# A change to a kernel

A Trainium2 kernel in Tile for eight cores. Each change is traced through the code before it is run; then its result is given, and at the end why.

## The reference

~~~python
import math
import jax, jax.numpy as jnp
from jax import lax
import numpy as np
D_MODEL = 1024
BATCH = 1
SEQ = 256
DEPTH = 2
RET_HEADS = 4
RET_QK_DIM = D_MODEL // RET_HEADS
RET_V_DIM = 2 * RET_QK_DIM
RET_QK_TOTAL = RET_HEADS * RET_QK_DIM
RET_V_TOTAL = RET_HEADS * RET_V_DIM
RET_IN_COLS = 2 * RET_QK_TOTAL + 2 * RET_V_TOTAL
RET_CHUNK = 128
ROPE_BASE = 10000.0
CONV_WIDTH = 3
D_FF = 7 * D_MODEL // 2
N_EXPERTS = 8
TOP_K = 2
NORM_EPS = 1e-6
kernel_name = "hybrid_retention_shortconv_moe"
def _rmsnorm(x, g):
    xf = x.astype(jnp.float32)
    y = xf * lax.rsqrt(jnp.mean(xf * xf, axis=-1, keepdims=True) + NORM_EPS)
    return (y * g.astype(jnp.float32)).astype(x.dtype)
def _rotary(t, pos):
    d = t.shape[-1]
    inv_freq = ROPE_BASE ** (-jnp.arange(0, d, 2, dtype=jnp.float32) / d)
    ang = pos[:, None] * inv_freq[None, :]
    cos = jnp.cos(ang)[None, :, None, :]
    sin = jnp.sin(ang)[None, :, None, :]
    t1, t2 = t[..., : d // 2], t[..., d // 2:]
    return jnp.concatenate([t1 * cos - t2 * sin, t1 * sin + t2 * cos], axis=-1)
def _retention(xn, w_in, w_out):
    b, s, _ = xn.shape
    proj = (xn @ w_in).astype(jnp.float32)
    q = proj[..., :RET_QK_TOTAL].reshape(b, s, RET_HEADS, RET_QK_DIM)
    k = proj[..., RET_QK_TOTAL:2 * RET_QK_TOTAL].reshape(b, s, RET_HEADS, RET_QK_DIM)
    v = proj[..., 2 * RET_QK_TOTAL:2 * RET_QK_TOTAL + RET_V_TOTAL].reshape(b, s, RET_HEADS, RET_V_DIM)
    g = proj[..., 2 * RET_QK_TOTAL + RET_V_TOTAL:]
    pos = jnp.arange(s, dtype=jnp.float32)
    q = _rotary(q, pos)
    k = _rotary(k, pos) * (RET_QK_DIM ** -0.5)
    nc = s // RET_CHUNK
    def to_chunks(t):
        return t.reshape(b, nc, RET_CHUNK, RET_HEADS, t.shape[-1]).transpose(1, 0, 3, 2, 4)
    qc, kc, vc = to_chunks(q), to_chunks(k), to_chunks(v)
    log_gamma = jnp.log(1.0 - 2.0 ** (-5.0 - jnp.arange(RET_HEADS, dtype=jnp.float32)))
    idx = jnp.arange(RET_CHUNK, dtype=jnp.float32)
    diff = idx[:, None] - idx[None, :]
    causal = diff >= 0
    intra_decay = jnp.where(causal[None], jnp.exp(jnp.where(causal, diff, 0.0)[None] * log_gamma[:, None, None]), 0.0)
    q_decay = jnp.exp((idx[None, :] + 1.0) * log_gamma[:, None])
    k_decay = jnp.exp((RET_CHUNK - 1.0 - idx[None, :]) * log_gamma[:, None])
    chunk_decay = jnp.exp(RET_CHUNK * log_gamma)
    def step(state, inp):
        q_i, k_i, v_i = inp
        scores = jnp.einsum('bhid,bhjd->bhij', q_i, k_i) * intra_decay[None]
        inner = jnp.einsum('bhij,bhje->bhie', scores, v_i)
        cross = jnp.einsum('bhid,bhde->bhie', q_i * q_decay[None, :, :, None], state)
        new_state = state * chunk_decay[None, :, None, None] + jnp.einsum(
            'bhjd,bhje->bhde', k_i * k_decay[None, :, :, None], v_i)
        return new_state, inner + cross
    state0 = jnp.zeros((b, RET_HEADS, RET_QK_DIM, RET_V_DIM), jnp.float32)
    _, o = lax.scan(step, state0, (qc, kc, vc))
    o = o.transpose(1, 0, 3, 2, 4).reshape(b, s, RET_HEADS, RET_V_DIM)
    o = o * lax.rsqrt(jnp.mean(o * o, axis=-1, keepdims=True) + NORM_EPS)
    o = jax.nn.silu(g) * o.reshape(b, s, RET_V_TOTAL)
    return o.astype(xn.dtype) @ w_out
def _short_conv(xn, w_in, w_conv, w_out):
    s = xn.shape[1]
    proj = xn @ w_in
    gate_b = proj[..., :D_MODEL]
    gate_c = proj[..., D_MODEL:2 * D_MODEL]
    h = proj[..., 2 * D_MODEL:]
    u = (gate_c * h).astype(jnp.float32)
    u_pad = jnp.pad(u, ((0, 0), (CONV_WIDTH - 1, 0), (0, 0)))
    wc = w_conv.astype(jnp.float32)
    y = sum(wc[j][None, None, :] * u_pad[:, j:j + s, :] for j in range(CONV_WIDTH))
    y = gate_b.astype(jnp.float32) * y
    return y.astype(xn.dtype) @ w_out
def _swiglu(xn, w_gate, w_up, w_down):
    return (jax.nn.silu(xn @ w_gate) * (xn @ w_up)) @ w_down
def _moe_swiglu(xn, w_router, w_gate_e, w_up_e, w_down_e):
    b, s, d = xn.shape
    t = xn.reshape(b * s, d)
    logits = (t @ w_router).astype(jnp.float32)
    top_vals, top_idx = lax.top_k(logits, TOP_K)
    top_w = jax.nn.softmax(top_vals, axis=-1)
    gates = jnp.sum(jax.nn.one_hot(top_idx, N_EXPERTS, dtype=jnp.float32) * top_w[..., None], axis=1)
    out = jnp.zeros((b * s, d), jnp.float32)
    for e in range(N_EXPERTS):
        h = jax.nn.silu(t @ w_gate_e[e]) * (t @ w_up_e[e])
        out = out + gates[:, e:e + 1] * (h @ w_down_e[e]).astype(jnp.float32)
    return out.astype(xn.dtype).reshape(b, s, d)
def setup_float32(seed: int = 0) -> dict:
    key = jax.random.key(0)
    ks = jax.random.split(key, 24)
    def w(k, shape, fan_in):
        return jax.random.normal(k, shape, jnp.float32) * (fan_in ** -0.5)
    def gain(k):
        return 1.0 + 0.02 * jax.random.normal(k, (D_MODEL,), jnp.float32)
    return {
        "x": jax.random.normal(ks[0], (BATCH, SEQ, D_MODEL), jnp.float32),
        "norm_mix0": gain(ks[1]),
        "ret_w_in": w(ks[2], (D_MODEL, RET_IN_COLS), D_MODEL),
        "ret_w_out": w(ks[3], (RET_V_TOTAL, D_MODEL), RET_V_TOTAL),
        "norm_ffn0": gain(ks[4]),
        "ffn_w_gate": w(ks[5], (D_MODEL, D_FF), D_MODEL),
        "ffn_w_up": w(ks[6], (D_MODEL, D_FF), D_MODEL),
        "ffn_w_down": w(ks[7], (D_FF, D_MODEL), D_FF),
        "norm_mix1": gain(ks[8]),
        "conv_w_in": w(ks[9], (D_MODEL, 3 * D_MODEL), D_MODEL),
        "conv_w": w(ks[10], (CONV_WIDTH, D_MODEL), CONV_WIDTH),
        "conv_w_out": w(ks[11], (D_MODEL, D_MODEL), D_MODEL),
        "norm_ffn1": gain(ks[12]),
        "moe_router": w(ks[13], (D_MODEL, N_EXPERTS), D_MODEL),
        "moe_w_gate": w(ks[14], (N_EXPERTS, D_MODEL, D_FF), D_MODEL),
        "moe_w_up": w(ks[15], (N_EXPERTS, D_MODEL, D_FF), D_MODEL),
        "moe_w_down": w(ks[16], (N_EXPERTS, D_FF, D_MODEL), D_FF),
        "norm_final": gain(ks[17]),
    }
def reference_float32(x, norm_mix0, ret_w_in, ret_w_out, norm_ffn0, ffn_w_gate, ffn_w_up, ffn_w_down,
              norm_mix1, conv_w_in, conv_w, conv_w_out, norm_ffn1, moe_router, moe_w_gate,
              moe_w_up, moe_w_down, norm_final):
    mixer_params = [(norm_mix0, ret_w_in, ret_w_out), (norm_mix1, conv_w_in, conv_w, conv_w_out)]
    ffn_params = [(norm_ffn0, ffn_w_gate, ffn_w_up, ffn_w_down),
                  (norm_ffn1, moe_router, moe_w_gate, moe_w_up, moe_w_down)]
    h = x
    for i in range(DEPTH):
        mp = mixer_params[i]
        if i % 2 == 0:
            h = h + _retention(_rmsnorm(h, mp[0]), mp[1], mp[2])
        else:
            h = h + _short_conv(_rmsnorm(h, mp[0]), mp[1], mp[2], mp[3])
        fp = ffn_params[i]
        if i % 2 == 0:
            h = h + _swiglu(_rmsnorm(h, fp[0]), fp[1], fp[2], fp[3])
        else:
            h = h + _moe_swiglu(_rmsnorm(h, fp[0]), fp[1], fp[2], fp[3], fp[4])
    return _rmsnorm(h, norm_final)
_drawn_inputs = setup_float32
def setup_float32(seed=0):
    import zlib
    import numpy as np
    out = dict(_drawn_inputs(seed))
    spreads = {}
    factors = {}
    for name, (base, spread) in spreads.items():
        noise = np.random.default_rng([zlib.crc32(name.encode()), seed]).standard_normal(out[name].shape)
        drawn = base * np.exp(spread * noise) if base else spread * noise
        out[name] = __import__('jax').numpy.asarray(drawn.astype(out[name].dtype))
    for name, factor in factors.items():
        out[name] = (out[name] * factor).astype(out[name].dtype)
    return out
def setup_inputs():
    return {k: jnp.asarray(v).astype(jnp.bfloat16) for k, v in setup_float32(0).items()}
def reference(**inputs):
    out = reference_float32(**{k: v.astype(jnp.float32) for k, v in inputs.items()})
    return jax.tree.map(lambda v: v.astype(jnp.bfloat16), out)
~~~

## The kernel

This version passes the check below. Parts that the changes do not touch are left out, as marked.

~~~python
import numpy as np
import ml_dtypes
from concourse import mybir
import concourse.bass as bass
BF = mybir.dt.bfloat16
HF = mybir.dt.float16
F32 = mybir.dt.float32
I32 = mybir.dt.int32
U32 = mybir.dt.uint32
ALU = mybir.AluOpType
ACT = mybir.ActivationFunctionType
AX = mybir.AxisListType
CORES = ("core_a", "core_b", "hbm")
EPS = 1e-6
SYNC = mybir.DependencyInfo(mybir.DependencyClass.Sync, mybir.DependencyReason.DATA)
D = 1024
FF = 3584
def input_shard_spec():
    return {
        "ret_w_out": (CORES, None),
        "norm_ffn0": (CORES,),
        "ffn_w_gate": (None, CORES),
# ... lines 23 to 51 left out
def kernel(tc, ins, outs):
    nc = tc.nc
    tabs = [nc.inline_tensor(t, name=f"tab{i}") for i, t in enumerate(_tables())]
    with tc.sbuf_pool(name="persist", bufs=1) as P, tc.sbuf_pool(name="big", bufs=1) as BP:
        bufs = [
            P.tile([128, 2, 8, 128], HF, name="rX"),
            P.tile([128, 2, 8, 128], HF, name="gX"),
            P.tile([128, 8, 2, 128], BF, name="h3all"),
            P.tile([8, 256], BF, name="ssr"),
            P.tile([8, 256], F32, name="ss1"),
            P.tile([8, 256], F32, name="ss2"),
            P.tile([128, 8, 18], F32, name="lgr"),
# ... lines 64 to 67 left out
def _body(tc, ins, out, cc, P, BP, bufs, tabs):
    nc = tc.nc
    V, S, G, T, Y = nc.vector, nc.scalar, nc.gpsimd, nc.tensor, nc.sync
    x = ins["x"]
    sems = list(cc.sems)
    rX, gX, h3all, ssr, ss1, ss2, lgr = bufs
    rope_d, dec_d, hot_d, sel_d = tabs
    def quarters(t):
        v = t[:].rearrange("p a b c -> p (a b c)").bitcast(BF)
        return [v[:, q * 512:(q + 1) * 512].rearrange("p (r f) -> p r f", r=8) for q in range(4)]
    mr, fin = quarters(rX), quarters(gX)
    WGU = 16384
    E0 = 7 * WGU
    R4, R5, R6 = 4 * WGU, 5 * WGU, 6 * WGU
    place = {
        "wq": E0, "wro": E0 + 16384, "wfg": E0 + 20480, "wfd": E0 + 34816, "wci": E0 + 43008, "wco": E0 + 49152,
        "t1": R6, "t2": R6 + 2048, "xn": R4, "sg": R6 + 6144, "qk": R6 + 8192, "diag": R6 + 10240,
        "junk": R6 + 13312,
        "x_sb": R5, "xT": R5 + 4096, "v": R5 + 8192, "osq": R5 + 9216, "aT": R5 + 10240, "orb": R5 + 11264,
        "rope": R5 + 12288, "dec": R5 + 13312, "sT": R5 + 13824, "orow": R5 + 14592, "xo": R5 + 15104,
        "tg": E0 + 1024, "ts": E0 + 3072, "hh": E0 + 5120, "rg1": E0, "inv1": E0 + 7168, "rb1": E0 + 8192,
        "r2": E0 + 9216, "cg": E0 + 10240, "u": E0 + 11264, "yv": E0 + 12320, "yb": E0 + 13344, "yT": E0 + 14368,
        "h3s": E0 + 14880, "lgs": E0 + 15392,
        "xTo": E0 + 13344, "rg0": R6 + 4096, "inv0": R6 + 5120, "f1": R6 + 12288, "rtmp": E0 + 15488, "gfr": R4 + 4096, "hT": E0, "wd0": E0 + 16384, "wd1": E0 + 30720, "wd2": 0, "wd3": WGU, "hgf": E0 + 45056, "yt": E0 + 49152,
    }
    def sb(shape, dt, name, bufs=1, tag=None):
        if name in place:
            return BP.tile(shape, dt, name=name, offset=place[name], tag=name, bufs=bufs)
        return P.tile(shape, dt, name=name, tag=tag or name, bufs=bufs)
    def xch(dst, src, **kw):
        sem = sems.pop(0)
        inc = cc.remote_dma_broadcast_einops(dst, src, remote_sem=sem, **kw)
        cc.wait_inc(sem, inc, acquire=[dst])
    def a2a(dst, src):
        xch(dst, src, rearrange="R P S F -> S P R F")
    def ag(dst, src):
        xch(dst, src, repeat="R p f -> S p R f")
    def ag_rows(dst, src):
        xch(dst, src, repeat="R p f -> S (R p) f")
    queue = []
    def ld(dst, src, w=6):
        i = Y.dma_start(out=dst, in_=src)
        if len(queue) >= w:
            tc.add_manual_dep(i.ins, queue[-w].name, SYNC, reason="bounded prefetch queue")
        queue.append(i.ins)
    x_src = x[0].rearrange("(h p) d -> p h d", p=128)
    x_sb = sb([128, 2, 1024], BF, "x_sb")
# ... lines 115 to 117 left out
        Y.dma_start(out=x_sb[:, h, :], in_=x_src[:, h, :])
    S.dma_start(out=gl0[:], in_=ins["norm_mix0"].rearrange("(k p) -> k p", p=128))
    wro = sb([128, 2, 1024], BF, "wro")
    Y.dma_start(out=wro[:, 0, :], in_=ins["ret_w_out"][0:128, :])
    pid = Y.partition_id()
    hd = pid // 2
    wq = sb([128, 8, 1024], BF, "wq")
    win = ins["ret_w_in"].rearrange("(k p) c -> p k c", p=128)
    rope = sb([128, 2, 256], HF, "rope")
    dec = sb([128, 256], HF, "dec")
    sel = sb([8, 128], BF, "sel")
    xo = sb([128, 2, 128], BF, "xo")
    wfg = sb([128, 8, 896], BF, "wfg")
    wfd = sb([112, 4, 1024], BF, "wfd")
    wci = sb([128, 8, 384], BF, "wci")
    wco = sb([128, 1024], BF, "wco")
    rtr = sb([128, 8], BF, "rtr")
    hot = sb([128, 16], F32, "hot")
    gfr = sb([1, 1024], BF, "gfr")
    offs = [1024 + hd * 256, hd * 256, 2048 + pid * 256, 4096 + pid * 256]
    for j, o in enumerate(offs):
        for kh in range(2):
            Y.dma_start(out=wq[:, kh * 4:kh * 4 + 4, j * 256:(j + 1) * 256], in_=win[:, kh * 4:kh * 4 + 4, bass.ds(o, 256)])
        if j == 0:
            Y.dma_start(out=rope[:], in_=rope_d[:, :].rearrange("p (a b) -> p a b", a=2))
        if j == 1:
            Y.dma_start(out=dec[:], in_=dec_d[bass.ds(pid * 128, 128), :])
    Y.dma_start(out=wro[:, 1, :], in_=ins["ret_w_out"][128:256, :])
    Y.dma_start(out=sel[:], in_=sel_d[bass.ds(pid * 8, 8), :])
    Y.dma_start(out=xo[:], in_=x_src[:, :, bass.ds(pid * 128, 128)])
    gsrc = ins["ffn_w_gate"].rearrange("(k p) c -> p k c", p=128)
    usrc = ins["ffn_w_up"].rearrange("(k p) c -> p k c", p=128)
    for k in range(0, 8, 2):
        ld(wfg[:, k:k + 2, 0:448], gsrc[:, k:k + 2, :], 4)
# ... lines 152 to 164 left out
    def load_gu(c):
        t = BP.tile([128, 8, 2, 512], BF, name=f"wgu{c}", offset=c * WGU, tag=f"wgu{c}")
        wgu.append(t)
        for k in range(8):
            ld(t[:, k, 0, :], wgs[:, k, c * 512:(c + 1) * 512])
            ld(t[:, k, 1, :], wus[:, k, c * 512:(c + 1) * 512])
    for c in range(4):
        load_gu(c)
    ident = sb([128, 128], BF, "ident")
# ... lines 174 to 177 left out
    ones = sb([128, 128], BF, "ones")
# ... lines 179 to 182 left out
    zer = sb([128, 512], BF, "zer")
    V.memset(zer[:], 0.0)
    G.memset(identf[:], 0.0)
    G.affine_select(out=identf[:], in_=identf[:], compare_op=ALU.not_equal, fill=1.0, base=0, pattern=[[-1, 128]], channel_multiplier=1)
# ... lines 187 to 193 left out
    G.affine_select(out=upper[:], in_=upper[:], compare_op=ALU.is_ge, fill=1.0, base=0, pattern=[[-1, 128]], channel_multiplier=1)
    G.iota(iota[:], pattern=[[1, 256]], base=0, channel_multiplier=0, allow_small_or_imprecise_dtypes=True)
    G.tensor_scalar(ident8[:], identf[:], 0.125, None, op0=ALU.mult)
    G.dma_start(out=gl[0:8, :], in_=ins["norm_ffn1"].rearrange("(k p) -> k p", p=128))
    G.dma_start(out=gl[8:9, :], in_=ins["norm_ffn0"].rearrange("(o d) -> o d", o=1))
    G.dma_start(out=gl[9:10, :], in_=ins["norm_mix1"].rearrange("(o d) -> o d", o=1))
    G.dma_start(out=gl[10:13, :], in_=ins["conv_w"][:, :])
    G.dma_start(out=gfr[:], in_=ins["norm_final"].rearrange("(o d) -> o d", o=1))
    G.dma_start(out=rtr[:], in_=ins["moe_router"][:, :])
    scr = sb([128, 1], F32, "scr")
    def rsqrt(o, i, scale=1.0):
        S.activation(o, i, ACT.Abs_reciprocal_sqrt, scale=scale, bias=epst[:])
    def preload(f):
        S.activation(scr[:], epst[:], f)
    xTo = sb([128, 256], F32, "xTo")
    h1T = sb([128, 256], F32, "h1T")
    h2T = sb([128, 256], F32, "h2T")
    h3T = sb([128, 256], F32, "h3T")
    hg = sb([128, 256], HF, "hg")
    sqT = sb([128, 256], F32, "sqT")
    ssrow = sb([1, 256], F32, "ssrow")
    rbc = sb([128, 256], F32, "rbc")
    gfin = sb([128, 1024], BF, "gfin")
    g8 = sb([128, 24], F32, "g8")
    rtg = sb([128, 8], F32, "rtg")
    with tc.psum_pool(name="pw", bufs=1) as PW:
        psa = tc.psum_pool(name="psa", bufs=7)
        PS = psa.__enter__()
        wt = PW.tile([128, 512], F32, name="wt")
        def ps():
            return PS.tile([128, 512], F32, name="ps", tag="ps")
        def psb():
            return PS.tile([128, 1024], BF, name="psb", tag="ps")
        def warm(n):
            for _ in range(n):
                T.matmul(wt[:], zer[:, 0:128], zer[:], start=True, stop=True)
# ... lines 230 to 238 left out
        def psh():
            return PS.tile([128, 1024], HF, name="psh", tag="ps")
# ... lines 241 to 264 left out
        diag = sb([128, 2, 256], F32, "diag")
        G.tensor_scalar(inv[:], ssq[:], 1.0 / D, EPS, op0=ALU.mult, op1=ALU.add)
        G.tensor_tensor(inv[:], inv[:], rt[:], op=ALU.mult)
        for h in range(2):
            G.tensor_scalar(diag[:, 0, h * 128:(h + 1) * 128], identf[:], rt[:, h:h + 1], None, op0=ALU.mult)
            G.tensor_scalar(diag[:, 1, h * 128:(h + 1) * 128], identf[:], inv[:, h:h + 1], None, op0=ALU.mult)
        def proj(col, pdst, c0):
            for i, k in enumerate((0, 4, 1, 5, 2, 6, 3, 7)):
                T.matmul(pdst[:, c0:c0 + 256], wq[:, k, col:col + 128], xT[:, k, :], start=(i == 0), stop=(i == 7))
        qk = sb([128, 2, 2, 256], HF, "qk")
        t1 = sb([128, 2, 256], F32, "t1")
        t2 = sb([128, 2, 256], F32, "t2")
        cos = rope[:, 0:1, :].to_broadcast([128, 2, 256])
        sin = rope[:, 1:2, :].to_broadcast([128, 2, 256])
        for w in range(2):
# ... lines 280 to 294 left out
        for dt in range(2):
            T.matmul(pS[:, 0:256], qk[:, 0, dt, 0:128], qk[:, 1, dt, :], start=(dt == 0), stop=(dt == 1))
        for dt in range(2):
            T.matmul(pS[:, 256:384], qk[:, 0, dt, 128:256], qk[:, 1, dt, 128:256], start=(dt == 0), stop=(dt == 1))
        sT = sb([128, 384], HF, "sT")
        V.scalar_tensor_tensor(sT[:, 0:256], pS[:, 0:256], 1.0 / 16, dec[:], op0=ALU.mult, op1=ALU.mult)
        V.scalar_tensor_tensor(sT[:, 256:384], pS[:, 256:384], 1.0 / 16, dec[:, 0:128], op0=ALU.mult, op1=ALU.mult)
        pgt = ps()
        for dt in range(2):
            proj(768 + dt * 128, pgt, dt * 256)
        sg = sb([128, 2, 256], F32, "sg")
        S.activation(sg[:], pgt[:].rearrange("p (a b) -> p a b", a=2), ACT.Silu)
        osq = sb([128, 2, 256], BF, "osq")
        aT = sb([128, 2, 256], HF, "aT")
        orow = sb([1, 256], BF, "orow")
        pos_ = []
        H = [slice(0, 128), slice(128, 256)]
        for h in range(2):
            po = ps()
            pos_.append(po[:, 0:256].rearrange("p (a b) -> p a b", a=2))
            for e in range(2):
                es = slice(e * 128, (e + 1) * 128)
                T.matmul(po[:, es], v[:, 0, es], sT[:, H[h]], start=True, stop=(h == 0))
                if h:
                    T.matmul(po[:, es], v[:, 1, es], sT[:, 256:384], start=False, stop=True)
        for h in range(2):
            S.activation(osq[:, :, H[h]], pos_[h], ACT.Square)
            V.tensor_tensor(aT[:, :, H[h]], sg[:, :, H[h]], pos_[h], op=ALU.mult)
        preload(ACT.Abs_reciprocal_sqrt)
        pss = ps()
        for e in range(2):
            T.matmul(pss[0:1, 0:256], ones[:, 0:1], osq[:, e, :], start=(e == 0), stop=(e == 1))
        V.tensor_copy(orow[:], pss[0:1, 0:256])
        ag_rows(ssr[:], orow[:])
        sgo = sb([128, 2, 8, 128], HF, "sgo", tag="b4")
        orb = sb([128, 256], F32, "orb")
        def banks():
            return [ps(), ps()]
        def col(pp_, r):
            return pp_[r // 4][:, (r % 4) * 128:(r % 4 + 1) * 128]
        def v4(t):
            return t[:].rearrange("p (a b) -> p a b", a=4)
        def bc(t, h, n, parts=128):
            return t[0:parts, H[h]].unsqueeze(1).to_broadcast([parts, n, 128])
        pyo = []
        for h in range(2):
            py = banks()
            pyo.append(py)
            for r in range(8):
                for e in range(2):
                    T.matmul(col(py, r), wro[:, e, r * 128:(r + 1) * 128], aT[:, e, H[h]], start=(e == 0), stop=(e == 1))
        prb = ps()
        T.matmul(prb[:, 0:256], sel[:], ssr[:], start=True, stop=True)
        rsqrt(orb[:], prb[:, 0:256])
        for h in range(2):
            for b in range(2):
                V.tensor_tensor(sgo[:, h, b * 4:b * 4 + 4, :], v4(pyo[h][b]), bc(orb, h, 4), op=ALU.mult)
            a2a(rX[:, h], sgo[:, h])
        ptx = psb()
        for h in range(2):
            T.transpose(ptx[:, h * 128:(h + 1) * 128], xo[:, h, :], ident[:])
        T.transpose(ptx[:, 256:269], gl[:], ident[0:13, 0:13])
        S.copy(g8[:, 8:21], ptx[:, 256:269])
        S.copy(xTo[:], ptx[:, 0:256])
        pr = ps()
        T.matmul(pr[:], onesf[:], diag[:].rearrange("p a b -> p (a b)"), start=True, stop=True)
        rg0 = sb([128, 256], F32, "rg0")
        inv0 = sb([128, 256], F32, "inv0")
        S.activation(rg0[:], pr[:, 0:256], ACT.Copy, scale=g8[:, 16:17])
        S.copy(inv0[:], pr[:, 256:512])
        for j in range(2):
            pf = ps()
            T.matmul(pf[:], ones[0:1, :], gfr[:, j * 512:(j + 1) * 512], start=True, stop=True)
            S.copy(gfin[:, j * 512:(j + 1) * 512], pf[:])
        for c in range(4, 6):
            load_gu(c)
        warm(2)
        def psum8(h):
            p = ps()
            for r in range(8):
                T.matmul(p[:, 0:128], identh[:], rX[:, h, r, :], start=(r == 0), stop=(r == 7))
            return p
        def ssum(hT_, dst_ss, h):
            S.activation(sqT[:, H[h]], hT_[:, H[h]], ACT.Square)
            p = ps()
            T.matmul(p[0:1, 0:128], onesf[:, 0:1], sqT[:, H[h]], start=True, stop=True)
            S.copy(ssrow[:, H[h]], p[0:1, 0:128])
            ag_rows(dst_ss[:, H[h]], ssrow[:, H[h]])
        def rstd(ss, h, scale, prev, r=None):
            p2 = ps()
            T.matmul(p2[:, 0:128], onesd[:], ss[:, H[h]], start=True, stop=True)
            rr = r if r is not None else sb([128, 256], F32, "rtmp")
            rsqrt(rr[:, H[h]], p2[:, 0:128])
            V.tensor_tensor(scale[:, H[h]], rr[:, H[h]], prev[:, H[h]], op=ALU.mult)
            return p2
        def res1(h):
            p = psum8(h)
            V.tensor_tensor(h1T[:, H[h]], p[:, 0:128], xTo[:, H[h]], op=ALU.add)
            V.tensor_tensor(hg[:, H[h]], h1T[:, H[h]], rg0[:, H[h]], op=ALU.mult)
            ag(gX[:, h], hg[:, H[h]])
        rg1 = sb([128, 256], F32, "rg1")
        inv1 = sb([128, 256], F32, "inv1")
        f1 = sb([128, 256], F32, "f1")
        res1(0)
        res1(1)
        ssum(h1T, ss1, 0)
        ssum(h1T, ss1, 1)
        warm(1)
        hh = sb([112, 2, 4, 128], HF, "hh")
        tgs = {}
        def gu(h, mm):
            pgu = ps()
            for j in range(2):
                m = mm * 2 + j
                for w in range(2):
                    c = w * 448 + m * 112
                    for k in range(8):
                        T.matmul(pgu[0:112, (j * 2 + w) * 128:(j * 2 + w + 1) * 128], wfg[:, k, c:c + 112], gX[:, h, k, :],
                                 start=(k == 0), stop=(k == 7))
            tgs[h, mm] = pgu[0:112, :].rearrange("p (j w f) -> p j w f", j=2, w=2)
        def act(h, mm):
            pv4 = tgs[h, mm]
            tg = sb([112, 2, 2, 128], F32, "tg")
            ts_ = sb([112, 2, 128], F32, "ts", bufs=2)
            V.tensor_tensor(tg[:].rearrange("p j w f -> p (j w) f"), pv4.rearrange("p j w f -> p (j w) f"), bc(f1, h, 4, 112), op=ALU.mult)
            S.activation(ts_[:], tg[:, :, 0, :], ACT.Silu)
            V.tensor_tensor(hh[:, h, mm * 2:mm * 2 + 2, :], ts_[:], tg[:, :, 1, :], op=ALU.mult)
        sg2 = sb([128, 2, 8, 128], HF, "sg2", tag="b4")
        def evac8(dst, py):
            S.copy(dst[:, 0:4, :], v4(py[0]))
            V.tensor_copy(dst[:, 4:8, :], v4(py[1]))
        def down_half(h, py, rs):
            for r in rs:
                for k in range(4):
                    T.matmul(col(py, r), wfd[:, k, r * 128:(r + 1) * 128], hh[:, h, k, :], start=(k == 0), stop=(k == 3))
        def down(h):
            py = banks()
            down_half(h, py, range(8))
            evac8(sg2[:, h], py)
            a2a(rX[:, h], sg2[:, h])
        def res2(h):
            p = psum8(h)
            V.tensor_tensor(h2T[:, H[h]], p[:, 0:128], h1T[:, H[h]], op=ALU.add)
            V.tensor_tensor(hg[:, H[h]], h2T[:, H[h]], rg1[:, H[h]], op=ALU.mult)
            ag(gX[:, h], hg[:, H[h]])
# ... lines 440 to 471 left out
        def conv_in(h):
            pc = ps()
            for j in (1, 2, 0):
                for k in range(8):
                    T.matmul(pc[:, j * 128:(j + 1) * 128], wci[:, k, j * 128:(j + 1) * 128], gX[:, h, k, :], start=(k == 0), stop=(k == 7))
            return pc
        def conv_raw(h, pc):
            S.copy(cg[:, H[h]], pc[:, 128:256])
            V.tensor_tensor(cg[:, H[h]], cg[:, H[h]], pc[:, 256:384], op=ALU.mult)
        def conv_mid(h, pc):
            hs = H[h]
            b0 = h * 128
            S.activation(r2[:, hs], rb1[:, hs], ACT.Square)
            V.tensor_tensor(yb[:, hs], pc[:, 0:128], rb1[:, hs], op=ALU.mult)
            V.tensor_tensor(u[:, b0 + 2:b0 + 130], cg[:, hs], r2[:, hs], op=ALU.mult)
            V.tensor_scalar(yv[:, hs], u[:, b0 + 2:b0 + 130], g8[:, 20:21], None, op0=ALU.mult)
            V.scalar_tensor_tensor(yv[:, hs], u[:, b0 + 1:b0 + 129], g8[:, 19:20], yv[:, hs], op0=ALU.mult, op1=ALU.add)
            V.scalar_tensor_tensor(yv[:, hs], u[:, b0:b0 + 128], g8[:, 18:19], yv[:, hs], op0=ALU.mult, op1=ALU.add)
            V.tensor_tensor(yT[:, hs], yv[:, hs], yb[:, hs], op=ALU.mult)
        def conv_out(h):
            py = banks()
            for r in range(8):
                T.matmul(col(py, r), wco[:, r * 128:(r + 1) * 128], yT[:, H[h]], start=True, stop=True)
            evac8(sg3[:, h], py)
            a2a(rX[:, h], sg3[:, h])
        pcA = conv_in(0)
        conv_raw(0, pcA)
        res2(1)
        rstd(ss2, 0, rb1, inv1)
        conv_mid(0, pcA)
        ssum(h2T, ss2, 1)
        conv_out(0)
        warm(1)
        pcB = conv_in(1)
        conv_raw(1, pcB)
        rstd(ss2, 1, rb1, inv1)
        conv_mid(1, pcB)
        warm(4)
        conv_out(1)
        gown = sb([128, 1], F32, "gown")
        gj = sb([128, 8], F32, "gj")
        V.tensor_tensor(gj[:], g8[:, 8:16], hot[:, 0:8], op=ALU.mult)
        V.tensor_reduce(gown[:], gj[:], axis=AX.X, op=ALU.add)
        V.tensor_scalar(rtg[:], rtr[:], gown[:], None, op0=ALU.mult)
        for h in range(2):
# ... lines 517 to 535 left out
        psa.__exit__(None, None, None)
        psb_ = tc.psum_pool(name="psb", bufs=1, reuse_waits="tile")
        PB = psb_.__enter__()
        def ps():
            return PB.tile([128, 512], F32, name="ps", tag="ps", bufs=2)
        def psb():
            return PB.tile([128, 1024], BF, name="psb", tag="ps", bufs=2)
        dd = [PB.tile([128, 512], F32, name=f"dd{i}") for i in range(5)]
# ... lines 544 to 572 left out
        cnt = sb([128, 1], I32, "cnt")
        mrs = sb([128, 2], F32, "mrs")
        V.tensor_tensor(mk[:], tm[:, :, 0], tm[:, :, 1], op=ALU.add)
        V.tensor_tensor(mrs[:], mk[:], rsd, op=ALU.mult)
        V.tensor_scalar(cnt[:], pp[:, 4:5], 1.0, None, op0=ALU.max)
        V.tensor_copy(pos[:], pp[:, 0:2])
        onehot = sb([128, 2, 256], BF, "onehot")
        for h in range(2):
            V.tensor_scalar(onehot[:, h, :], iota[:], pos[:, h:h + 1], mrs[:, h:h + 1], op0=ALU.is_equal, op1=ALU.mult)
        cntv = T.value_load(cnt[0:1, 0:1], min_val=1, max_val=256)
        sr = T.shape_register(4)
        T.move_shape([sr], [[(1, cntv)]])
        def dyn(ap):
            return ap.shape_from_register(sr)
# ... lines 587 to 600 left out
        wd = [sb([128, 28, 256], BF, f"wd{q}") for q in range(2)]
        hT = sb([128, 28, 256], BF, "hT")
        wds = ins["moe_w_down"][0].rearrange("(k p) d -> p k d", p=128)
        def load_wd(q):
            for k2 in range(14):
                ld(wd[q][:, k2 * 2:k2 * 2 + 2, :], wds[:, k2 * 2:k2 * 2 + 2, q * 256:(q + 1) * 256])
# ... lines 607 to 614 left out
        for m in range(28):
# ... lines 616 to 620 left out
            ts_ = sb([128, 256], F32, "mts", bufs=3)
            S.activation(ts_[:], t[:, 0:256], ACT.Silu)
            V.tensor_tensor(hT[:, m, :], ts_[:], t[:, 256:512], op=ALU.mult)
            if m % 4 == 3 and m < 8:
                wd.append(sb([128, 28, 256], BF, f"wd{len(wd)}"))
                load_wd(len(wd) - 1)
            if m in (4, 6):
                h = (m - 4) // 2
                V.tensor_tensor(lj[:], lgv[:, h, 0:8], hot[:, 0:8], op=ALU.mult)
                V.tensor_reduce(le[:, h:h + 1], lj[:], axis=AX.X, op=ALU.add)
            if m == 8:
                V.scalar_tensor_tensor(z[:], le[:], 2.0, top[:, :, 0], op0=ALU.mult, op1=ALU.subtract)
# ... lines 633 to 642 left out
            if m == 22:
                pq = psb()
                for st in range(2):
                    for h in range(2):
                        T.transpose(pq[:, st * 256 + h * 128:st * 256 + (h + 1) * 128], pgm[:, h, st * 128:(st + 1) * 128], ident[:])
                V.tensor_copy(gs[:], pq[:, 0:512].rearrange("p (a b) -> p a b", a=2))
        preload(ACT.Abs_reciprocal_sqrt)
        hgf = sb([128, 2, 1024], BF, "hgf")
        sqs = sb([128, 2, 4], F32, "sqs")
        jk = sb([128, 256], BF, "jk")
        def reduce_gather(q):
            h4 = sb([128, 64], BF, "h4", bufs=2)
            with nc.allow_low_precision(reason="bf16 hidden state"):
                V.tensor_reduce(h4[:], mr[q].rearrange("p r f -> p f r"), axis=AX.X, op=ALU.add)
            ag(fin[q], h4[:])
        def post(q, eng):
            fv = fin[q].rearrange("p r (h j) -> p h r j", h=2)
            for h in range(2):
                S.activation(jk[:].rearrange("p (r j) -> p r j", r=8), fv[:, h], ACT.Square, accum_out=sqs[:, h, q:q + 1])
                eng.tensor_tensor(hgf[:, h, q * 256:(q + 1) * 256].rearrange("p (r j) -> p r j", r=8), fv[:, h],
                                  gfin[:, q * 256:(q + 1) * 256].rearrange("p (r j) -> p r j", r=8), op=ALU.mult)
        snds = {}
        def down_mm(q, ks):
            pyy = dd[3:5] if q % 2 else dd[0:2]
            for k in ks:
                for dt in range(2):
                    T.matmul(dyn(pyy[dt][:, 0:256]), wd[q][:, k, dt * 128:(dt + 1) * 128],
                             dyn(hT[:, k, :]), start=(k == 0), stop=(k == 27))
        def down_evac(q):
            pyy = dd[3:5] if q % 2 else dd[0:2]
            yt = sb([128, 2, 256], BF, "yt", bufs=2)
            S.copy(yt[:, 0, :], pyy[0][:, 0:256])
            V.tensor_copy(yt[:, 1, :], pyy[1][:, 0:256])
            return yt
        def turn(yt):
            y = sb([128, 2, 256], BF, "y", bufs=2)
            for st in range(2):
                pt = psb()
                for dt in range(2):
                    T.transpose(pt[:, dt * 128:dt * 128 + 128], yt[:, dt, st * 128:(st + 1) * 128], ident[:])
                if st:
                    S.copy(y[:, 1, :], pt[:, 0:256])
                else:
                    V.tensor_copy(y[:, 0, :], pt[:, 0:256])
            return y
        def scatter(q, y):
            snd = sb([128, 8, 64], BF, "snd", bufs=2)
            sv = snd[:].rearrange("p s (h j) -> p s h j", h=2)
            pos = [ps(), ps()]
            for h in range(2):
                T.matmul(pos[h][:, 0:256], ident8[:], h3all[:, 2 * q:2 * q + 2, h, :], start=True, stop=False)
            for h in range(2):
                for st in range(2):
                    T.matmul(pos[h][:, 0:256], gs[:, st, h * 128:(h + 1) * 128], y[:, st, :], start=False, stop=(st == 1))
                src = pos[h][:, 0:256].rearrange("p (s j) -> p s j", s=8)
                if h:
                    S.copy(sv[:, :, h, :], src)
                else:
                    V.tensor_copy(sv[:, :, h, :], src)
            a2a(mr[q], snd[:])
        def reduce_pe(q):
            h4 = sb([128, 64], BF, "h4", bufs=2)
            p = ps()
            for r in range(8):
                T.matmul(p[:, 0:64], ident[:], mr[q][:, r, :], start=(r == 0), stop=(r == 7))
            S.copy(h4[:], p[:, 0:64])
            ag(fin[q], h4[:])
        down_mm(0, range(28))
        yt = down_evac(0)
        for q in range(1, 4):
            down_mm(q, range(0, 10))
            y = turn(yt)
            down_mm(q, range(10, 20))
            scatter(q - 1, y)
            if q == 3:
                reduce_gather(0)
            down_mm(q, range(20, 28))
            yt = down_evac(q)
        scatter(3, turn(yt))
        reduce_pe(1)
        reduce_pe(2)
        post(0, V)
        reduce_gather(3)
        post(1, V)
        post(2, V)
        post(3, V)
        sf = sb([128, 2], F32, "sf")
        V.tensor_reduce(sf[:], sqs[:], axis=AX.X, op=ALU.add)
        rsqrt(sf[:], sf[:], 1.0 / D)
        for h in range(2):
            for j in range(2):
                js = slice(j * 512, (j + 1) * 512)
                V.tensor_scalar(hgf[:, h, js], hgf[:, h, js], sf[:, h:h + 1], None, op0=ALU.mult)
                (Y if j == 0 else S).dma_start(out=out[0, h * 128:(h + 1) * 128, js], in_=hgf[:, h, js])
        psb_.__exit__(None, None, None)
~~~

## The check

Each version is built for the chip and then run in the instruction-level simulator with its race detector on. The run must end, and the outputs must be finite and agree with the reference within bounds. A version can fail by a data race, a semaphore race, a deadlock, NaN or inf, wrong values, a read of memory that it has not written, or a refusal by the build. The simulator fills memory that was never written with NaN and refuses most reads of bytes that still belong to an earlier tile. Tile gives a tile its slot at its first write; tiles of one tag take their slots in the order in which the code first writes them, while other ready work may be reordered; a deadlock over slots is found when the kernel is built.

## Change 1, to the kernel above

~~~diff
--- before.py
+++ after.py
@@ -55,7 +55,7 @@
     with tc.sbuf_pool(name="persist", bufs=1) as P, tc.sbuf_pool(name="big", bufs=1) as BP:
         bufs = [
             P.tile([128, 2, 8, 128], HF, name="rX"),
-            P.tile([128, 2, 8, 128], HF, name="gX"),
+            P.tile([128, 2112], HF, name="gX"),
             P.tile([128, 8, 2, 128], BF, name="h3all"),
             P.tile([8, 256], BF, name="ssr"),
             P.tile([8, 256], F32, name="ss1"),
@@ -70,12 +70,13 @@
     V, S, G, T, Y = nc.vector, nc.scalar, nc.gpsimd, nc.tensor, nc.sync
     x = ins["x"]
     sems = list(cc.sems)
-    rX, gX, h3all, ssr, ss1, ss2, lgr = bufs
+    rX, gXt, h3all, ssr, ss1, ss2, lgr = bufs
+    gX = gXt[:, 0:2048].rearrange("p (a b c) -> p a b c", a=2, b=8)
     rope_d, dec_d, hot_d, sel_d = tabs
-    def quarters(t):
-        v = t[:].rearrange("p a b c -> p (a b c)").bitcast(BF)
-        return [v[:, q * 512:(q + 1) * 512].rearrange("p (r f) -> p r f", r=8) for q in range(4)]
-    mr, fin = quarters(rX), quarters(gX)
+    mflat = rX[:].rearrange("p a b c -> p (a b c)").bitcast(BF)
+    fflat = gXt[:].bitcast(BF)
+    mr = [mflat[:, 0:1536].rearrange("p (r f) -> p r f", r=8), mflat[:, 1536:2048].rearrange("p (r f) -> p r f", r=8)]
+    fin = [fflat[:, 0:1568].rearrange("p (r f) -> p r f", r=8), fflat[:, 1568:2112].rearrange("p (r f) -> p r f", r=8)]
     WGU = 16384
     E0 = 7 * WGU
     R4, R5, R6 = 4 * WGU, 5 * WGU, 6 * WGU
@@ -88,7 +89,7 @@
         "tg": E0 + 1024, "ts": E0 + 3072, "hh": E0 + 5120, "rg1": E0, "inv1": E0 + 7168, "rb1": E0 + 8192,
         "r2": E0 + 9216, "cg": E0 + 10240, "u": E0 + 11264, "yv": E0 + 12320, "yb": E0 + 13344, "yT": E0 + 14368,
         "h3s": E0 + 14880, "lgs": E0 + 15392,
-        "xTo": E0 + 13344, "rg0": R6 + 4096, "inv0": R6 + 5120, "f1": R6 + 12288, "rtmp": E0 + 15488, "gfr": R4 + 4096, "hT": E0, "wd0": E0 + 16384, "wd1": E0 + 30720, "wd2": 0, "wd3": WGU, "hgf": E0 + 45056, "yt": E0 + 49152,
+        "xTo": E0 + 13344, "rg0": R6 + 4096, "inv0": R6 + 5120, "f1": R6 + 12288, "rtmp": E0 + 15488, "gfr": R4 + 4096, "hT": E0, "wd0": E0 + 16384, "wd1": E0 + 30720, "wd2": 0, "wd3": WGU, "hgf": E0 + 45056, "yt": E0 + 49152, "snd0": R4, "snd1": R4 + 3072,
     }
     def sb(shape, dt, name, bufs=1, tag=None):
         if name in place:
@@ -126,14 +127,14 @@
     rope = sb([128, 2, 256], HF, "rope")
     dec = sb([128, 256], HF, "dec")
     sel = sb([8, 128], BF, "sel")
-    xo = sb([128, 2, 128], BF, "xo")
+    ppid = T.partition_id()
     wfg = sb([128, 8, 896], BF, "wfg")
     wfd = sb([112, 4, 1024], BF, "wfd")
     wci = sb([128, 8, 384], BF, "wci")
     wco = sb([128, 1024], BF, "wco")
     rtr = sb([128, 8], BF, "rtr")
     hot = sb([128, 16], F32, "hot")
-    gfr = sb([1, 1024], BF, "gfr")
+    gfr = sb([1, 4, 32], BF, "gfr")
     offs = [1024 + hd * 256, hd * 256, 2048 + pid * 256, 4096 + pid * 256]
     for j, o in enumerate(offs):
         for kh in range(2):
@@ -143,8 +144,8 @@
         if j == 1:
             Y.dma_start(out=dec[:], in_=dec_d[bass.ds(pid * 128, 128), :])
     Y.dma_start(out=wro[:, 1, :], in_=ins["ret_w_out"][128:256, :])
+    Y.dma_start(out=gfr[:], in_=ins["norm_final"].rearrange("(o q c) -> o q c", o=1, q=4)[:, :, bass.ds(pid * 32, 32)])
     Y.dma_start(out=sel[:], in_=sel_d[bass.ds(pid * 8, 8), :])
-    Y.dma_start(out=xo[:], in_=x_src[:, :, bass.ds(pid * 128, 128)])
     gsrc = ins["ffn_w_gate"].rearrange("(k p) c -> p k c", p=128)
     usrc = ins["ffn_w_up"].rearrange("(k p) c -> p k c", p=128)
     for k in range(0, 8, 2):
@@ -198,7 +199,6 @@
     G.dma_start(out=gl[8:9, :], in_=ins["norm_ffn0"].rearrange("(o d) -> o d", o=1))
     G.dma_start(out=gl[9:10, :], in_=ins["norm_mix1"].rearrange("(o d) -> o d", o=1))
     G.dma_start(out=gl[10:13, :], in_=ins["conv_w"][:, :])
-    G.dma_start(out=gfr[:], in_=ins["norm_final"].rearrange("(o d) -> o d", o=1))
     G.dma_start(out=rtr[:], in_=ins["moe_router"][:, :])
     scr = sb([128, 1], F32, "scr")
     def rsqrt(o, i, scale=1.0):
@@ -213,7 +213,7 @@
     sqT = sb([128, 256], F32, "sqT")
     ssrow = sb([1, 256], F32, "ssrow")
     rbc = sb([128, 256], F32, "rbc")
-    gfin = sb([128, 1024], BF, "gfin")
+    gfin = sb([128, 4, 1, 32], F32, "gfin")
     g8 = sb([128, 24], F32, "g8")
     rtg = sb([128, 8], F32, "rtg")
     with tc.psum_pool(name="pw", bufs=1) as PW:
@@ -268,8 +268,8 @@
         for h in range(2):
             G.tensor_scalar(diag[:, 0, h * 128:(h + 1) * 128], identf[:], rt[:, h:h + 1], None, op0=ALU.mult)
             G.tensor_scalar(diag[:, 1, h * 128:(h + 1) * 128], identf[:], inv[:, h:h + 1], None, op0=ALU.mult)
-        def proj(col, pdst, c0):
-            for i, k in enumerate((0, 4, 1, 5, 2, 6, 3, 7)):
+        def proj(col, pdst, c0, lo=0, hi=8):
+            for i, k in list(enumerate((0, 4, 1, 5, 2, 6, 3, 7)))[lo:hi]:
                 T.matmul(pdst[:, c0:c0 + 256], wq[:, k, col:col + 128], xT[:, k, :], start=(i == 0), stop=(i == 7))
         qk = sb([128, 2, 2, 256], HF, "qk")
         t1 = sb([128, 2, 256], F32, "t1")
@@ -299,11 +299,9 @@
         sT = sb([128, 384], HF, "sT")
         V.scalar_tensor_tensor(sT[:, 0:256], pS[:, 0:256], 1.0 / 16, dec[:], op0=ALU.mult, op1=ALU.mult)
         V.scalar_tensor_tensor(sT[:, 256:384], pS[:, 256:384], 1.0 / 16, dec[:, 0:128], op0=ALU.mult, op1=ALU.mult)
-        pgt = ps()
-        for dt in range(2):
-            proj(768 + dt * 128, pgt, dt * 256)
+        pgt = [ps(), ps()]
+        proj(768, pgt[0], 0)
         sg = sb([128, 2, 256], F32, "sg")
-        S.activation(sg[:], pgt[:].rearrange("p (a b) -> p a b", a=2), ACT.Silu)
         osq = sb([128, 2, 256], BF, "osq")
         aT = sb([128, 2, 256], HF, "aT")
         orow = sb([1, 256], BF, "orow")
@@ -317,15 +315,19 @@
                 T.matmul(po[:, es], v[:, 0, es], sT[:, H[h]], start=True, stop=(h == 0))
                 if h:
                     T.matmul(po[:, es], v[:, 1, es], sT[:, 256:384], start=False, stop=True)
-        for h in range(2):
             S.activation(osq[:, :, H[h]], pos_[h], ACT.Square)
-            V.tensor_tensor(aT[:, :, H[h]], sg[:, :, H[h]], pos_[h], op=ALU.mult)
-        preload(ACT.Abs_reciprocal_sqrt)
+        S.activation(sg[:, 0, :], pgt[0][:, 0:256], ACT.Silu)
+        proj(896, pgt[1], 0, 0, 5)
         pss = ps()
         for e in range(2):
             T.matmul(pss[0:1, 0:256], ones[:, 0:1], osq[:, e, :], start=(e == 0), stop=(e == 1))
         V.tensor_copy(orow[:], pss[0:1, 0:256])
         ag_rows(ssr[:], orow[:])
+        proj(896, pgt[1], 0, 5, 8)
+        S.activation(sg[:, 1, :], pgt[1][:, 0:256], ACT.Silu)
+        for h in range(2):
+            V.tensor_tensor(aT[:, :, H[h]], sg[:, :, H[h]], pos_[h], op=ALU.mult)
+        preload(ACT.Abs_reciprocal_sqrt)
         sgo = sb([128, 2, 8, 128], HF, "sgo", tag="b4")
         orb = sb([128, 256], F32, "orb")
         def banks():
@@ -336,23 +338,24 @@
             return t[:].rearrange("p (a b) -> p a b", a=4)
         def bc(t, h, n, parts=128):
             return t[0:parts, H[h]].unsqueeze(1).to_broadcast([parts, n, 128])
-        pyo = []
-        for h in range(2):
-            py = banks()
-            pyo.append(py)
-            for r in range(8):
+        pyo = [banks(), banks()]
+        def out_proj(h, rs):
+            for r in rs:
                 for e in range(2):
-                    T.matmul(col(py, r), wro[:, e, r * 128:(r + 1) * 128], aT[:, e, H[h]], start=(e == 0), stop=(e == 1))
+                    T.matmul(col(pyo[h], r), wro[:, e, r * 128:(r + 1) * 128], aT[:, e, H[h]], start=(e == 0), stop=(e == 1))
+        out_proj(0, range(8))
+        out_proj(1, range(4))
         prb = ps()
         T.matmul(prb[:, 0:256], sel[:], ssr[:], start=True, stop=True)
         rsqrt(orb[:], prb[:, 0:256])
+        out_proj(1, range(4, 8))
         for h in range(2):
             for b in range(2):
                 V.tensor_tensor(sgo[:, h, b * 4:b * 4 + 4, :], v4(pyo[h][b]), bc(orb, h, 4), op=ALU.mult)
             a2a(rX[:, h], sgo[:, h])
         ptx = psb()
         for h in range(2):
-            T.transpose(ptx[:, h * 128:(h + 1) * 128], xo[:, h, :], ident[:])
+            T.transpose(ptx[:, h * 128:(h + 1) * 128], x_sb[:, h, bass.ds(ppid * 128, 128)], ident[:])
         T.transpose(ptx[:, 256:269], gl[:], ident[0:13, 0:13])
         S.copy(g8[:, 8:21], ptx[:, 256:269])
         S.copy(xTo[:], ptx[:, 0:256])
@@ -362,10 +365,9 @@
         inv0 = sb([128, 256], F32, "inv0")
         S.activation(rg0[:], pr[:, 0:256], ACT.Copy, scale=g8[:, 16:17])
         S.copy(inv0[:], pr[:, 256:512])
-        for j in range(2):
-            pf = ps()
-            T.matmul(pf[:], ones[0:1, :], gfr[:, j * 512:(j + 1) * 512], start=True, stop=True)
-            S.copy(gfin[:, j * 512:(j + 1) * 512], pf[:])
+        pf = ps()
+        T.matmul(pf[:, 0:128], ones[0:1, :], gfr[:].rearrange("o q c -> o (q c)"), start=True, stop=True)
+        S.copy(gfin[:].rearrange("p q o c -> p (q o c)"), pf[:, 0:128])
         for c in range(4, 6):
             load_gu(c)
         warm(2)
@@ -396,10 +398,10 @@
         inv1 = sb([128, 256], F32, "inv1")
         f1 = sb([128, 256], F32, "f1")
         res1(0)
+        warm(4)
         res1(1)
         ssum(h1T, ss1, 0)
         ssum(h1T, ss1, 1)
-        warm(1)
         hh = sb([112, 2, 4, 128], HF, "hh")
         tgs = {}
         def gu(h, mm):
@@ -496,17 +498,18 @@
             a2a(rX[:, h], sg3[:, h])
         pcA = conv_in(0)
         conv_raw(0, pcA)
+        warm(2)
         res2(1)
         rstd(ss2, 0, rb1, inv1)
+        ssum(h2T, ss2, 1)
         conv_mid(0, pcA)
-        ssum(h2T, ss2, 1)
-        conv_out(0)
-        warm(1)
+        warm(4)
         pcB = conv_in(1)
         conv_raw(1, pcB)
+        conv_out(0)
         rstd(ss2, 1, rb1, inv1)
         conv_mid(1, pcB)
-        warm(4)
+        warm(3)
         conv_out(1)
         gown = sb([128, 1], F32, "gown")
         gj = sb([128, 8], F32, "gj")
@@ -576,6 +579,7 @@
         V.tensor_tensor(mrs[:], mk[:], rsd, op=ALU.mult)
         V.tensor_scalar(cnt[:], pp[:, 4:5], 1.0, None, op0=ALU.max)
         V.tensor_copy(pos[:], pp[:, 0:2])
+        cntf = sb([128, 1], F32, "cntf")
         onehot = sb([128, 2, 256], BF, "onehot")
         for h in range(2):
             V.tensor_scalar(onehot[:, h, :], iota[:], pos[:, h:h + 1], mrs[:, h:h + 1], op0=ALU.is_equal, op1=ALU.mult)
@@ -624,6 +628,8 @@
             if m % 4 == 3 and m < 8:
                 wd.append(sb([128, 28, 256], BF, f"wd{len(wd)}"))
                 load_wd(len(wd) - 1)
+            if m == 3:
+                V.tensor_scalar(cntf[:], cnt[:], 128.5, None, op0=ALU.is_gt)
             if m in (4, 6):
                 h = (m - 4) // 2
                 V.tensor_tensor(lj[:], lgv[:, h, 0:8], hot[:, 0:8], op=ALU.mult)
@@ -648,20 +654,27 @@
                 V.tensor_copy(gs[:], pq[:, 0:512].rearrange("p (a b) -> p a b", a=2))
         preload(ACT.Abs_reciprocal_sqrt)
         hgf = sb([128, 2, 1024], BF, "hgf")
-        sqs = sb([128, 2, 4], F32, "sqs")
-        jk = sb([128, 256], BF, "jk")
-        def reduce_gather(q):
-            h4 = sb([128, 64], BF, "h4", bufs=2)
-            with nc.allow_low_precision(reason="bf16 hidden state"):
-                V.tensor_reduce(h4[:], mr[q].rearrange("p r f -> p f r"), axis=AX.X, op=ALU.add)
-            ag(fin[q], h4[:])
-        def post(q, eng):
-            fv = fin[q].rearrange("p r (h j) -> p h r j", h=2)
+        sqs = sb([128, 2, 2], F32, "sqs")
+        jk = sb([128, 3, 32], BF, "jk")
+        cnt2 = sb([128, 1], I32, "cnt2")
+        V.tensor_scalar(cnt2[:], cntf[:], 255.0, 1.0, op0=ALU.mult, op1=ALU.add)
+        def reduce(i):
+            n = (3, 1)[i]
+            h4 = sb([128, n * 64 + 4], BF, f"h4{i}")
+            ss = h4[:, n * 64:n * 64 + 4].bitcast(F32)
+            p = ps()
+            for r in range(8):
+                T.matmul(p[:, 0:n * 64], ident[:], mr[i][:, r, :], start=(r == 0), stop=(r == 7))
+            pv = p[:, 0:n * 64].rearrange("p (q h j) -> p q h j", q=n, h=2)
             for h in range(2):
-                S.activation(jk[:].rearrange("p (r j) -> p r j", r=8), fv[:, h], ACT.Square, accum_out=sqs[:, h, q:q + 1])
-                eng.tensor_tensor(hgf[:, h, q * 256:(q + 1) * 256].rearrange("p (r j) -> p r j", r=8), fv[:, h],
-                                  gfin[:, q * 256:(q + 1) * 256].rearrange("p (r j) -> p r j", r=8), op=ALU.mult)
-        snds = {}
+                S.activation(jk[:, 0:n, :], pv[:, :, h, :], ACT.Square, accum_out=ss[:, h:h + 1])
+            V.tensor_tensor(h4[:, 0:n * 64].rearrange("p (q h j) -> p q h j", q=n, h=2), pv,
+                            gfin[:, i * 3:i * 3 + n].to_broadcast([128, n, 2, 32]), op=ALU.mult)
+            ag(fin[i], h4[:])
+        def sums(i):
+            n = (3, 1)[i]
+            V.tensor_reduce(sqs[:, i, :], fin[i][:, :, n * 64:n * 64 + 4].bitcast(F32).rearrange("p r h -> p h r"), axis=AX.X, op=ALU.add)
+        snds = [sb([128, 8, (3, 1)[i] * 64], BF, f"snd{i}") for i in range(2)]
         def down_mm(q, ks):
             pyy = dd[3:5] if q % 2 else dd[0:2]
             for k in ks:
@@ -686,8 +699,8 @@
                     V.tensor_copy(y[:, 0, :], pt[:, 0:256])
             return y
         def scatter(q, y):
-            snd = sb([128, 8, 64], BF, "snd", bufs=2)
-            sv = snd[:].rearrange("p s (h j) -> p s h j", h=2)
+            snd = snds[q // 3]
+            sv = snd[:, :, (q % 3) * 64:(q % 3) * 64 + 64].rearrange("p s (h j) -> p s h j", h=2)
             pos = [ps(), ps()]
             for h in range(2):
                 T.matmul(pos[h][:, 0:256], ident8[:], h3all[:, 2 * q:2 * q + 2, h, :], start=True, stop=False)
@@ -699,39 +712,58 @@
                     S.copy(sv[:, :, h, :], src)
                 else:
                     V.tensor_copy(sv[:, :, h, :], src)
-            a2a(mr[q], snd[:])
-        def reduce_pe(q):
-            h4 = sb([128, 64], BF, "h4", bufs=2)
-            p = ps()
-            for r in range(8):
-                T.matmul(p[:, 0:64], ident[:], mr[q][:, r, :], start=(r == 0), stop=(r == 7))
-            S.copy(h4[:], p[:, 0:64])
-            ag(fin[q], h4[:])
+            if q >= 2:
+                a2a(mr[q - 2], snd[:])
+        def down3_mm(ks):
+            for k in ks:
+                T.matmul(dd[3][:, 0:256], hT[:, k, 0:128], wd[3][:, k, :], start=(k == 0), stop=(k == 27))
+                T.matmul(dd[4][:, 0:256].shape_from_register(sr2), hT[:, k, 128:256],
+                         wd[3][:, k, :].shape_from_register(sr2), start=False, stop=(k == 27), skip_group_check=True)
         down_mm(0, range(28))
         yt = down_evac(0)
-        for q in range(1, 4):
+        for q in range(1, 3):
             down_mm(q, range(0, 10))
             y = turn(yt)
             down_mm(q, range(10, 20))
             scatter(q - 1, y)
-            if q == 3:
-                reduce_gather(0)
             down_mm(q, range(20, 28))
             yt = down_evac(q)
-        scatter(3, turn(yt))
-        reduce_pe(1)
-        reduce_pe(2)
-        post(0, V)
-        reduce_gather(3)
-        post(1, V)
-        post(2, V)
-        post(3, V)
+        sr2 = T.shape_register(4)
+        T.move_shape([sr2], [[(1, T.value_load(cnt2[0:1, 0:1], min_val=1, max_val=256))]])
+        T.matmul(dd[4][:, 0:256], zer[:, 0:128], zer[:, 0:256], start=True, stop=False, skip_group_check=True)
+        down3_mm(range(0, 8))
+        y = turn(yt)
+        down3_mm(range(8, 16))
+        scatter(2, y)
+        down3_mm(range(16, 28))
+        y = sb([128, 2, 256], BF, "y", bufs=2)
+        V.tensor_copy(y[:, 0, :], dd[3][:, 0:256])
+        S.copy(y[:, 1, :], dd[4][:, 0:256])
+        scatter(3, y)
+        reduce(0)
+        reduce(1)
+        sums(0)
+        sums(1)
         sf = sb([128, 2], F32, "sf")
-        V.tensor_reduce(sf[:], sqs[:], axis=AX.X, op=ALU.add)
+        V.tensor_tensor(sf[:], sqs[:, 0, :], sqs[:, 1, :], op=ALU.add)
         rsqrt(sf[:], sf[:], 1.0 / D)
-        for h in range(2):
-            for j in range(2):
-                js = slice(j * 512, (j + 1) * 512)
-                V.tensor_scalar(hgf[:, h, js], hgf[:, h, js], sf[:, h:h + 1], None, op0=ALU.mult)
-                (Y if j == 0 else S).dma_start(out=out[0, h * 128:(h + 1) * 128, js], in_=hgf[:, h, js])
+        def final(eng, h, qs):
+            q0, q1 = qs
+            i = q0 // 3
+            src = fin[i][:, :, (q0 - 3 * i) * 64:(q1 - 3 * i) * 64].rearrange("p r (q h j) -> p q h r j", h=2, j=32)[:, :, h]
+            dst = hgf[:, h, q0 * 256:q1 * 256].rearrange("p (q r j) -> p q r j", r=8, j=32)
+            if eng is S:
+                S.activation(dst, src, ACT.Copy, scale=sf[:, h:h + 1])
+            else:
+                eng.tensor_scalar(dst, src, sf[:, h:h + 1], None, op0=ALU.mult)
+        def store(eng, h, j):
+            eng.dma_start(out=out[0, h * 128:(h + 1) * 128, j * 512:(j + 1) * 512], in_=hgf[:, h, j * 512:(j + 1) * 512])
+        final(V, 0, (0, 2))
+        store(Y, 0, 0)
+        final(S, 1, (0, 2))
+        store(S, 1, 0)
+        for h in range(2):
+            final(V, h, (2, 3))
+            final(V, h, (3, 4))
+            store(Y, h, 1)
         psb_.__exit__(None, None, None)
~~~

### Trace

1. The hunks, in order.
- `gX` becomes `[128, 2112]` HF as `gXt`; `gX` is a view of columns 0:2048. `mr` and `fin` shrink from four quarters to two pieces.
- `snd0` and `snd1` get places at R4 and R4 + 3072.
- `xo` goes; `ppid` arrives, and `x_sb` is read by a dynamic slice on TensorE. `gfr` is `[1,4,32]`, loaded on Y. `gfin` is `[128,4,1,32]` F32.
- `proj` takes `lo, hi`; `pgt` is two banks; the second Silu, `aT` and the preload move after the gather of `orow`.
- `out_proj` is split around `prb`. Warm-ups move.
- `ssum(h2T, ss2, 1)`, `conv_out(0)` and `conv_in(1)` are reordered.
- `cntf`, `cnt2` and `sr2` choose a dynamic width for `dd[4]`.
- `reduce`, `sums`, `scatter`, `down3_mm`, `final` and `store` replace the old tail.

2. Layout of the pieces. `fin[0]` is 1568 = 8 × 196 columns and `fin[1]` is 544 = 8 × 68; the sum 2112 fits `gXt`. `mr[0]` is 8 × 192 = 1536 and `mr[1]` 8 × 64 = 512, filling `rX` exactly. The FP32 tail in `h4` starts at byte 384 or 128. In `fin[0]` row r it starts at byte 392r + 384; in `fin[1]` at 3136 + 136r + 128. All are multiples of 4, so the Trainium skill's SBUF page rule, start at a multiple of the element size, holds.

3. Can a peer write `fin[0]` over `gX` while `conv_in(1)` here still reads it? A peer sends `ag(fin[0], ...)` only after `mr[0]` arrived from every core. This core sends `mr[0]` in `scatter(2, y)`, whose data depend on `h3all`, which follows the second convolution half, which read `gX[:, 1]`. Likewise `mr[0]` now reaches into `rX[:, 1]`; its sender needs `h3all` from all cores, and those values come after each core's `rX` sums. The summing lines are left out, but the old four pieces covered the same whole of `rX`.

4. `x_sb` is read late: what may have replaced it? It holds R5 to R5 + 4096. `xT` starts at R5 + 4096 and the other R5 names lie above. `load_gu(5)` writes `offset=c * WGU` = R5, and stands after the transposes, so its first write waits for that reader. `ds(ppid*128,128)` selects the 128 columns that `xo` used to fetch. The lines between that read `x` are partly left out; `xn` has its own place at R4.

5. `gfr` at R4 + 4096 lies just past `xn` (4096 bytes), before `load_gu(4)`. Its source is `[1,4,256]` sliced at `pid*32`, so gain index is q·256 + 32·pid + j. `scatter` reads `pos[h]` as `(s j)`, giving destination s the dims q·256 + 32s + j. They match. The matmul has one contraction row, `ones[0:1,:]` by 128 columns, and fills all of `gfin`.

6. PSUM in the retention part, tag `ps`, seven slots. First writes run `pgt[0]`, `po` 0, `po` 1, `pgt[1]`, `pss`: five live at most, with `pS` gone after `sT`. Then `pyo[0]` takes two, `pyo[1][0]` one, `prb` one, and `pyo[1][1]` is first written after `prb`: five. `po` is released by `aT`, which precedes `out_proj`. No slot waits for a later one. `proj(896, ..., 0, 5)` issues i = 0..4 with start at 0, then 5..7 with stop at 7; `pss` between them is another bank, so its `first_mm` does not clear the open group's bits.

7. Convolution order. `conv_in(1)` needs `gX[:,1]`, sent by `res2(1)` above it, so no core waits on `conv_out(0)` for it. `conv_mid(1)` at `u[:, 128:256]` needs `u` columns 128 and 129 from `conv_mid(0)`, still earlier. `pcA`, `pcB` and two banks fit seven slots. Every core pops semaphores in the same program order, and there are four exchanges in the tail rather than eight.

8. `down3_mm` swaps operands: stationary `hT[:, k, 0:128]`, moving `wd[3][:, k, :]`, so `dd[3]` is token by dim, exactly the layout `turn` makes. Columns of `hT` past the count are written by the full-width `V.tensor_tensor(hT[:, m, :], ...)`; each garbage token stays in its own output row and is weighted by zero in `gs`.

9. Is `dd[4]` sound when only one column runs? `cnt > 128.5` gives `cnt2` 1·255 + 1 = 256, otherwise 1. A zero matmul with `start=True` writes 0:256 and sets the bits there; the Trainium skill's PSUM page says later matmuls without `first_mm` then add. With width 1, columns 1..255 stay zero and column 0 is finite; no token beyond 128 is selected. With 256 the full sum runs. `dd[4]` was last used by q = 1, evacuated before this; q = 2 uses `dd[0:2]`. `cnt2` is written before `value_load` reads it.

10. Could `snd0` meet live weights? It spans R4 to R4 + 3072, `snd1` to R4 + 4096; `wgu4` there serves the earlier m loop. The send tile's first write must wait for those readers. `scatter` 0, 1, 2 fill columns 0:64, 64:128, 128:192 before `a2a(mr[0])`; `scatter(3)` fills `snd1`. `y` has two slots and four tiles; the fourth replaces the one read by `scatter(1)`, finished earlier.

11. The norm. `Square` reads `p` before the gain, and `accum_out` fills both FP32 words, so all 196 columns are written before `ag`. `sums` reduces over r into `sqs[:, i, :]`; both rows are added, scaled by 1/D. `final` for (0,2) takes 0:128, for (2,3) 128:192, for (3,4) piece 1 at 0:64; each maps to q·256 + r·32 + j. Both halves are written before their `store`. `V.tensor_tensor` has one PSUM and one SBUF input, which is legal. The two readers of `p` on S and V share a bank, and Tile orders them.

12. Does carrying FP32 words as BF halves harm them? The exchange only moves bytes, and the arithmetic reads them back as FP32. A finiteness test on the moved BF halves would be the one objection, and nothing printed applies one there. Growth in `persist` is 128 bytes for `gXt` plus small tiles, against 1536 saved in `gfin` and the old `snd` buffers gone.

13. No fault is established. The riskiest new access is the partial-width accumulation into `dd[4]`; it is closed by the zero matmul with `start=True` ahead of it. Next is the packed FP32 tail, whose alignment holds. Builder acceptance of the strided bitcast and the second shape register leaves some doubt. The forecast is a pass.

Verdict before the run: it passes the check (chance of passing: 77 in 100).

### Result

The version produced NaN or inf.

~~~text
concourse.bass_interp.WorkerFailure: Worker process crashed during simulation: 1 (exit code 1), 2 (exit code 1), 5 (exit code 1), 8 (exit code 1)
Worker 1 raised bass_rust.NonfiniteError: h40_2123 has 1 nan elements, 0.003985969387755102%
(The other workers' errors are in this exception's `raised`, and on stderr.)
~~~

## Why change 1 failed

Another version passed the same check. Against the failing version:

~~~diff
--- before.py
+++ after.py
@@ -76,6 +76,8 @@
     mflat = rX[:].rearrange("p a b c -> p (a b c)").bitcast(BF)
     fflat = gXt[:].bitcast(BF)
     mr = [mflat[:, 0:1536].rearrange("p (r f) -> p r f", r=8), mflat[:, 1536:2048].rearrange("p (r f) -> p r f", r=8)]
+    f32flat = gXt[:].bitcast(F32)
+    fin32 = [f32flat[:, 0:784].rearrange("p (r f) -> p r f", r=8), f32flat[:, 784:1056].rearrange("p (r f) -> p r f", r=8)]
     fin = [fflat[:, 0:1568].rearrange("p (r f) -> p r f", r=8), fflat[:, 1568:2112].rearrange("p (r f) -> p r f", r=8)]
     WGU = 16384
     E0 = 7 * WGU
@@ -660,20 +662,20 @@
         V.tensor_scalar(cnt2[:], cntf[:], 255.0, 1.0, op0=ALU.mult, op1=ALU.add)
         def reduce(i):
             n = (3, 1)[i]
-            h4 = sb([128, n * 64 + 4], BF, f"h4{i}")
-            ss = h4[:, n * 64:n * 64 + 4].bitcast(F32)
+            h4 = sb([128, n * 32 + 2], F32, f"h4{i}")
+            ss = h4[:, n * 32:n * 32 + 2]
             p = ps()
             for r in range(8):
                 T.matmul(p[:, 0:n * 64], ident[:], mr[i][:, r, :], start=(r == 0), stop=(r == 7))
             pv = p[:, 0:n * 64].rearrange("p (q h j) -> p q h j", q=n, h=2)
             for h in range(2):
                 S.activation(jk[:, 0:n, :], pv[:, :, h, :], ACT.Square, accum_out=ss[:, h:h + 1])
-            V.tensor_tensor(h4[:, 0:n * 64].rearrange("p (q h j) -> p q h j", q=n, h=2), pv,
+            V.tensor_tensor(h4[:, 0:n * 32].bitcast(BF).rearrange("p (q h j) -> p q h j", q=n, h=2), pv,
                             gfin[:, i * 3:i * 3 + n].to_broadcast([128, n, 2, 32]), op=ALU.mult)
-            ag(fin[i], h4[:])
+            ag(fin32[i], h4[:])
         def sums(i):
             n = (3, 1)[i]
-            V.tensor_reduce(sqs[:, i, :], fin[i][:, :, n * 64:n * 64 + 4].bitcast(F32).rearrange("p r h -> p h r"), axis=AX.X, op=ALU.add)
+            V.tensor_reduce(sqs[:, i, :], fin32[i][:, :, n * 32:n * 32 + 2].rearrange("p r h -> p h r"), axis=AX.X, op=ALU.add)
         snds = [sb([128, 8, (3, 1)[i] * 64], BF, f"snd{i}") for i in range(2)]
         def down_mm(q, ks):
             pyy = dd[3:5] if q % 2 else dd[0:2]
~~~

The message names `h40_2123`, so the tile is `h4` of `reduce(0)`. Its shape is `[128, n * 64 + 4]` with n = 3, which is 128 × 196 = 25088 BF elements, and 1/25088 is exactly the reported 0.003985969387755102%.

The last four BF columns are `ss = h4[:, n * 64:n * 64 + 4].bitcast(F32)`, two FP32 sums of squares written by `accum_out`. As BF, the high half of a finite FP32 is finite. The low half is arbitrary mantissa bits; 254 of 65536 patterns have an all-ones exponent and a nonzero mantissa, which is NaN. With 256 low halves per tile, about one is expected (if the bits are uniform). The check likely met it at `ag(fin[i], h4[:])`, which reads the tile as BF; the message names no instruction.

The repair declares `h4` as F32 `[128, n * 32 + 2]` and sends through `fin32`, with the same bytes at the same places. A pair of finite BF values read as one FP32 takes its exponent from the high one, so it is finite. This removes the cause of the complaint rather than hiding a bad value.

On a chip only the checker objects: the exchange carries the bytes, and `sums` reads them back as F32.

The trace in hindsight. Step 12 reached the place and let it go: "A finiteness test on the moved BF halves would be the one objection, and nothing printed applies one there." The printed check lists NaN or inf as a failure of its own, beside wrong values and not limited to the outputs, so a test of the typed BF tile itself could not be ruled out.

What was assumed is that arithmetic on FP32 is all that counts. The declaration `sb([128, n * 64 + 4], BF, f"h4{i}")` beside `.bitcast(F32)` and `ag(fin[i], h4[:])` shows a BF read of raw FP32 mantissas. Counting 2 sums × 128 partitions = 256 low halves at 254/65536 each gives about one NaN per tile if the bits are uniform, and each core sends two such tiles, so a failure on some core of eight was nearly sure. Step 11 stopped at "all 196 columns are written", and step 2 at alignment; both are right but neither asks what the columns hold as BF. Step 13 should have ranked this tail first.

To carry over. When a change packs FP32 words into a tile declared as a 16-bit float and moves the tile under that type, count the low halves that can read as NaN, because the simulator's finiteness check goes by the dtype of the view through which the bytes are read, which is the declared dtype where the read takes no bitcast. Sending the same bytes through an F32 view, with finite BF pairs, avoids it.
